# A change to a kernel

A Trainium2 kernel in Tile. Each change is traced through the code before it is run; then its result is given, and at the end why.

## The inputs

From the reference program:

~~~python
D_MODEL = 2048
BATCH = 1
SEQ = 128
DEPTH = 2
DEC_BATCH = 1
DEC_SEQ = 512
PAST_LEN = 128
GRID_W = 64
WIN_R = 8
WIN_C = 16
Q_BLOCK = 128
EPS = 1e-6
ROPE_BASE = 10000.0
N_EVEN = (DEPTH + 1) // 2
N_ODD = DEPTH // 2
NA_DIM = 128
NA_WIDTH = D_MODEL // 2
NA_HEADS = NA_WIDTH // NA_DIM
MLA_NOPE = 128
MLA_ROPE = 64
MLA_V = 128
MLA_WIDTH = D_MODEL // 2
MLA_HEADS = MLA_WIDTH // MLA_V
MLA_Q_LORA = D_MODEL // 4
MLA_KV_LORA = D_MODEL // 8
EVEN_SPLITS = (NA_WIDTH, NA_WIDTH, NA_WIDTH, NA_WIDTH, MLA_Q_LORA, MLA_KV_LORA, MLA_ROPE, MLA_WIDTH)
EVEN_IN = 4 * NA_WIDTH + MLA_Q_LORA + MLA_KV_LORA + MLA_ROPE + MLA_WIDTH
DIFF_HEADS = 8
DIFF_D = D_MODEL // (2 * DIFF_HEADS)
DIFF_WIDTH = 2 * DIFF_HEADS * DIFF_D
ODD_IN = 4 * DIFF_WIDTH
NA_SCALE = NA_DIM ** -0.5
MLA_SCALE = (MLA_NOPE + MLA_ROPE) ** -0.5
DIFF_SCALE = DIFF_D ** -0.5
kernel_name = 'hybrid_diffusion_na_mla_diffattn_step'
~~~

The reference program's inputs, by name, type and shape:

~~~text
x_prompt: float32 [1, 128, 2048]
x_sample: float32 [1, 512, 2048]
cache_na_k: float32 [1, 1, 128, 8, 128]
cache_na_v: float32 [1, 1, 128, 8, 128]
cache_mla_ckv: float32 [1, 1, 128, 256]
cache_mla_kpe: float32 [1, 1, 128, 64]
cache_diff_k: float32 [1, 1, 128, 8, 256]
cache_diff_v: float32 [1, 1, 128, 8, 256]
c: float32 [1, 2048]
c_ctx: float32 [2048]
w_ada: float32 [2, 2048, 6144]
b_ada: float32 [2, 6144]
g_pre: float32 [2, 2048]
g_post: float32 [2, 2048]
w_in_even: float32 [1, 2048, 5952]
w_out_even: float32 [1, 2048, 2048]
na_rpb: float32 [1, 8, 15, 31]
mla_g_q: float32 [1, 512]
mla_w_uq: float32 [1, 512, 1536]
mla_g_kv: float32 [1, 256]
mla_w_ukv: float32 [1, 256, 2048]
w_in_odd: float32 [1, 2048, 8192]
w_out_odd: float32 [1, 2048, 2048]
diff_lambda: float32 [1, 4, 128]
diff_g: float32 [1, 256]
~~~

## The kernel

This version passes the check below. Parts that the changes do not touch are left out, as marked.

~~~python
import math
from contextlib import ExitStack
import concourse.bass as bass
from concourse import mybir
from concourse._compat import with_exitstack
from concourse.masks import make_identity
F32 = mybir.dt.float32
F32R = mybir.dt.float32r
AF = mybir.ActivationFunctionType
ALU = mybir.AluOpType
AX = mybir.AxisListType
D = 2048
NL = 512
NP = 128
NT = NL + NP
NA, NB = 384, 256
NH = NT // 2
GROUPS = ((0, NH), (NH, NH))
HL, HP = NL // 2, NP // 2
KT = D // 128
EPS = 1e-6
GRID_W = 64
ROWS = NL // GRID_W
NA_HEADS = 8
# ... lines 25 to 35 stand in the diff
NA_KE0 = [16, 0, 0, 0]
NA_MASK0 = [0, 256, 256, 640]
NA_RANGE = [(0, 256), (0, 384), (128, 512), (256, 512)]
@with_exitstack
def model(ctx, tc, i, o):
    nc = tc.nc
    cp = ctx.enter_context(tc.tile_pool(name="const", bufs=1))
    dp = ctx.enter_context(tc.tile_pool(name="dram", bufs=1, space=bass.MemoryType.DRAM))
    def pool(name, **kw):
        return tc.tile_pool(name=name, bufs=1, reuse_waits="tile", **kw)
    def space(stack, name, psum=False):
        return stack.enter_context(pool(name, **({"space": bass.MemoryType.PSUM} if psum else {})))
    banks_, keep, even, odd_ = ExitStack(), ExitStack(), ExitStack(), ExitStack()
    pp = space(banks_, "ps0", True)
    wp, ap = space(keep, "w0"), space(even, "act0")
    start_ = ExitStack()
    ap1, mp_ = space(start_, "act1"), space(start_, "mod0")
    xp = None
    mm = nc.tensor.matmul
    sub = ALU.subtract
    twice = ["pj"]
    def bank(tag):
        return pp.tile([128, 1024 if tag in ("sc", "tr") else 512], F32, tag=tag, bufs=2 if tag in twice else 1, name=tag)
    def cycle(*tags):
        while True:
            for tag in tags:
                t = bank(tag)
                yield t[:, :512]
                if tag in ("sc", "tr"):
                    yield t[:, 512:]
    def half2(t):
        return t.rearrange("p (h n) -> p h n", h=2)
    def hi_lo(src, hi, lo):
        nc.scalar.copy(out=hi, in_=src)
        nc.vector.tensor_tensor(out=lo, in0=src, in1=hi.bitcast(F32), op=sub)
    def load_raw(src, n=1024, parts=1):
# ... lines 72 to 76 left out
    def w_split(src=None, n=1024, raw=None):
# ... lines 78 to 108 left out
    u_dram = [[dp.tile([2, 128, NT], F32, name=f"u{l}_dram{k}") for k in range(KT // 2)] for l in range(2)]
    x1_dram = dp.tile([5, 128, D], F32, name="x1_dram")
    g_dram = [dp.tile([32, 128], F32, name=f"g_dram{l}") for l in range(2)]
    qm_dram = [dp.tile([128, NT], F32, name=f"qm_dram{b}") for b in range(12)]
    cf_dram = [dp.tile([128, NT], F32, name=f"cf_dram{b}") for b in range(7)]
    h_dram = [dp.tile([KT, 128, 2, NH], F32, name=f"h_dram{l}") for l in range(2)]
    pj_dram = [{k: [dp.tile([128, NT], F32, name=f"pj{l}_{k}{b}") for b in range((8, 16)[l])] for k in ("kqvgm", "kqvg")[l]}
# ... lines 116 to 118 left out
    def flat_act():
        return [ap.tile([128, KT * NA], F32R, tag=f"act0{x}", name=f"act0{x}") for x in "hl"]
# ... lines 121 to 126 left out
    def rstd_small(pool, ss, n, width, tag, bufs=2):
# ... lines 128 to 131 left out
        nc.vector.tensor_scalar(out=v, in0=ss, scalar1=1.0 / width, scalar2=EPS, op0=ALU.mult, op1=ALU.add)
        nc.gpsimd.tensor_tensor(out=y, in0=v, in1=nhalf[:, :n], op=ALU.pow)
        nc.vector.tensor_tensor(out=z, in0=y, in1=y, op=ALU.mult)
        nc.vector.tensor_tensor(out=z, in0=z, in1=v, op=ALU.mult)
        nc.vector.tensor_scalar(out=z, in0=z, scalar1=-0.5, scalar2=1.5, op0=ALU.mult, op1=ALU.add)
        nc.vector.tensor_tensor(out=y, in0=y, in1=z, op=ALU.mult)
        return y
    def transpose_to(ps, src, nblk):
        for b in range(nblk):
            nc.tensor.transpose(out=ps[:, b * 128:(b + 1) * 128], in_=src[:, b * 128:(b + 1) * 128], identity=ident)
    def ada(l, chunks, small="ada"):
        ps = bank("ada")
        for x, n in enumerate(chunks):
            for q in range(4):
                raw = mp_.tile([128, 1024], F32, tag="araw", bufs=ARAWB, name="araw")
                nc.sync.dma_start(out=raw, in_=i["wada"][l, n, q])
# ... lines 148 to 154 stand in the diff
        pt = bank(small)
        transpose_to(pt, ad, 4)
        s = mp_.tile([128, 4, 2], F32, tag="ads", bufs=2, name="ads")
        nc.vector.tensor_reduce(out=s, in_=pt[:, :512].rearrange("p (b j m) -> p b m j", b=4, j=4)[:, :, 0:2, :],
                                op=ALU.add, axis=AX.X)
        for x, n in enumerate(chunks):
            k0 = (n % 8) * 2
            dst = (shift, gscale, gate.rearrange("p m k -> p k m"))[n // 8][:, k0:k0 + 2, :]
            nc.vector.tensor_tensor(out=dst, in0=s[:, 2 * x:2 * x + 2], in1=bada[:, l, 2 * n:2 * n + 2, :], op=ALU.add)
            if n >= 16:
                nc.vector.tensor_tensor(out=dst, in0=dst, in1=gpost[:, l, k0:k0 + 2, :], op=ALU.mult)
            elif n >= 8:
                nc.vector.scalar_tensor_tensor(out=dst, in0=dst, scalar=1.0, in1=gpre[:, l, k0:k0 + 2, :],
                                               op0=ALU.add, op1=ALU.mult)
        if chunks[-1] == 23:
            pt = bank(small)
            nc.tensor.transpose(out=pt[:32, :128], in_=gate.rearrange("p m k -> p (m k)"), identity=ident)
            grow = mp_.tile([128, 512], F32, tag="ad", bufs=1, name="grow")[:32, :128]
            nc.scalar.copy(out=grow, in_=pt[:32, :128])
            nc.sync.dma_start(out=g_dram[l], in_=grow)
        yield
    def run(gen):
        for _ in gen:
            pass
    side = iter(())
    def side_step(n=1):
        for _ in range(n):
            next(side, None)
    def passes(hi, lo, ah, al):
        return ((hi, ah), (hi, al), (lo, ah))
    def nat_mms(outs, toks, wh, wl, first, last):
        for (out, opens), (ah, al) in zip(outs, toks):
            for n, (a, w) in enumerate(((ah, wh), (ah, wl), (al, wh))):
                mm(out, lhsT=a, rhs=w, start=(first and n == 0 and opens), stop=(last and n == 2),
                   skip_group_check=True)
    def softmax(pool, src, dst, z, shape3=False):
        m = pool.tile([128, 1], F32, tag="smm", bufs=4, name="smm")
        nc.vector.tensor_reduce(out=m, in_=src, op=ALU.max, axis=AX.XY if shape3 else AX.X, negate=True)
        nc.scalar.activation(out=dst, in_=src, func=AF.Exp, bias=m, accum_out=z)
    def rope(pool, xs, cos, sin, width, out):
        hw = width // 2
        for b in range(0, 128, width):
            for a, c in ((b, b + hw), (b + hw, b)):
                nc.vector.tensor_tensor(out=out[a:a + hw], in0=xs[c:c + hw], in1=sin[c:c + hw], op=ALU.mult)
        nc.vector.tensor_tensor(out=xs, in0=xs, in1=cos, op=ALU.mult)
        nc.vector.tensor_tensor(out=out, in0=out, in1=xs, op=ALU.add)
    act0, spare = first_half()
    act = [act0, [ap1.tile([128, KT, NH], F32R, tag=f"act1{x}", name=f"act1{x}") for x in "hl"]]
    first = ada(0, (0, 8), "po")
    with pool("x") as sp:
        trs = cycle("tr", "sc")
        xt = [sp.tile([128, D], F32, tag="x", bufs=5, name="x") for _ in range(5)]
# ... lines 207 to 210 left out
        for t, x in enumerate(xt):
# ... lines 212 to 217 left out
            nc.vector.tensor_tensor(out=ss, in0=ss2[:, 0:1], in1=ss2[:, 1:2], op=ALU.add)
            r = rstd_small(sp, ss, 1, D, "r")
            dg = mp_.tile([128, 128], F32, tag="dg", bufs=2, name="dg")
            nc.vector.tensor_scalar(out=dg, in0=ident, scalar1=r, scalar2=None, op0=ALU.mult)
            for kb in range(4):
                pt = next(trs)
                for b in range(4):
                    c = (kb * 4 + b) * 128
                    mm(pt[:, b * 128:(b + 1) * 128], lhsT=x[:, c:c + 128], rhs=dg, start=True, stop=True)
                ks = slice(kb * 4, (kb + 1) * 4)
                pt = pt.rearrange("p (k n) -> p k n", k=4)
                if t < 4:
                    hi_lo(pt, *[y[:, ks, (t % 2) * 128:(t % 2 + 1) * 128] for y in act[t // 2]])
# ... lines 231 to 239 stand in the diff
        accs = cycle("pj", "sc", "po", "pj")
        for p in range(8):
            if p == 0:
                run(first)
            ws = [w_split(i["wS"][p, :, 0:1024]), w_split(i["wS"][p, :, 1024:1792], 768)]
            ht = cfp.tile([128, 2, NT], F32, tag="ht", bufs=2, name="ht")
            for kk in range(2):
                k = 2 * p + kk
                for g, (n0, n) in enumerate(GROUPS):
                    for m, sl in ((0, slice(0, HL)), (1, slice(HL, NH))):
                        hk = ht[:, kk, n0 + sl.start:n0 + sl.stop]
                        nc.scalar.activation(out=hk, in_=act[g][0].bitcast(F32)[:, k, sl], func=AF.Identity,
                                             scale=gscale[:, k, m:m + 1], bias=shift[:, k, m:m + 1])
                        nc.vector.scalar_tensor_tensor(out=hk, in0=act[g][1].bitcast(F32)[:, k, sl],
                                                       scalar=gscale[:, k, m:m + 1], in1=hk, op0=ALU.mult, op1=ALU.add)
            ks = slice(2 * p, 2 * p + 2)
            for g, (n0, n) in enumerate(GROUPS):
                hi_lo(ht[:, :, n0:n0 + n], act[g][0][:, ks], act[g][1][:, ks])
            nc.sync.dma_start(out=h_dram[0][ks].rearrange("k p h n -> p k (h n)"), in_=ht)
            if p < 7:
                run(ada(0, (p + 1, 9 + p), "tr"))
            for b in range(7):
                hi, lo = ws[b // 4]
                for g, (n0, n) in enumerate(GROUPS):
                    ps = next(accs)
                    for kk in range(2):
                        c = ((b % 4) * 2 + kk) * 128
                        for x, (w, a) in enumerate(passes(hi, lo, *act[g])):
                            mm(ps[:, :n], lhsT=w[:, c:c + 128], rhs=a[:, 2 * p + kk],
                               start=(kk == 0 and x == 0), stop=(kk == 1 and x == 2))
                    dst = cf[b][:, n0:n0 + n]
                    if p == 0:
                        nc.scalar.copy(out=dst, in_=ps[:, :n])
                    else:
                        nc.vector.tensor_tensor(out=dst, in0=dst, in1=ps[:, :n], op=ALU.add)
# ... lines 275 to 300 left out
    def project_pairs(l, B0, spare, early):
        with pool(f"operands{l}") as sp:
# ... lines 303 to 308 left out
            src = h_dram[l].rearrange("k p h n -> p k h n")
# ... lines 310 to 339 left out
    def products(l, ops, spare, early):
        nonlocal pp
        groups, NE_ = PAIRS[l], NE[l]
        for _ in early:
# ... lines 344 to 347 left out
        with pool(f"str{l}") as sp:
# ... lines 349 to 389 left out
            def rope_steps(xs, kind, b):
# ... lines 391 to 394 left out
                ps = pj_dram[1][kind][b][:, NL:].rearrange("p (h n) -> p h n", h=2)
# ... lines 396 to 404 left out
                scale = DIFF_SCALE if kind == "q" else 1.0
# ... lines 406 to 421 left out
            def store1(kind, b, half, src, add):
                xs = xp.tile([128, NH], F32, tag="xs1", bufs=2, name="xs1")
                if half == 0:
                    nc.scalar.copy(out=xs, in_=src)
                    src = xs
# ... lines 427 to 433 left out
                ps = slice(half * HP, (half + 1) * HP)
# ... lines 435 to 442 left out
            for n in range(n_all):
# ... lines 444 to 447 left out
                r0, b0, r1, b1, _ = groups[g]
                if x == 0:
                    banks = [bank(t)[:, :NH] for t in ("b0", "b1", "pj")]
# ... lines 451 to 454 left out
                product(out, ws.pop(0), ops[PRODUCTS[x]], x in (0, 1, 3) or (is_early and x == 6))
                if x == (2 if is_early else 3):
                    xs = sp.tile([128, 2, NH], F32, tag="xs", name="xs")
                    nc.vector.tensor_tensor(out=xs[:, 0], in0=stash if is_early else out, in1=s_part[0], op=ALU.add)
                if x < 3:
                    nc.scalar.copy(out=s_part[x], in_=out)
                elif x == 4:
                    store1(r1, b1, 1, out, s_part[1])
                elif x == 5:
                    nc.vector.tensor_tensor(out=xs[:, 1], in0=out, in1=s_part[2], op=ALU.add)
                    new = (rope_steps if l else plain_steps)(xs, r0, b0)
                    next(new)
# ... lines 467 to 471 left out
                next(rope, None)
            for _ in rope:
                pass
    xp = space(even, "xs")
    project_pairs(0, act0, spare, early_products(0, act0))
    even.close()
    banks_.close()
    pp = space(banks_, "ps1", True)
    twice[:] = ["sc"]
    mctx = ExitStack()
    mp_ = space(mctx, "mod1")
# ... lines 483 to 494 stand in the diff
    nc.sync.dma_start(out=gkv, in_=i["gkv"])
    ckh = mp.tile([128, 2, 768], F32R, name="ckh")
    ckl = mp.tile([128, 2, 768], F32R, name="ckl")
    kps = mp.tile([128, NT], F32R, name="kps")
    kpf = mp.tile([128, 128], F32, name="kpf")
    nc.sync.dma_start(out=gsub, in_=i["diff_g"])
    nc.vector.tensor_scalar(out=gsub, in0=gsub, scalar1=(1.0 - LAM_INIT) * 0.5, scalar2=None, op0=ALU.mult)
    with pool("lam") as lp:
        lamb = lp.tile([128, 4, 128], F32, name="lamb")
        nc.sync.dma_start(out=lamb, in_=i["lam"].partition_broadcast(128))
        lam2 = lp.tile([128, 2], F32, name="lam2")
        for s in range(2):
            nc.vector.tensor_tensor(out=lamb[:, 2 * s], in0=lamb[:, 2 * s], in1=lamb[:, 2 * s + 1], op=ALU.mult)
            nc.vector.tensor_reduce(out=lam2[:, s:s + 1], in_=lamb[:, 2 * s], op=ALU.add, axis=AX.X)
        nc.scalar.activation(out=lam2, in_=lam2, func=AF.Exp)
        nc.vector.tensor_tensor(out=nlam, in0=lam2[:, 1:2], in1=lam2[:, 0:1], op=sub)
        nc.vector.tensor_scalar(out=nlam, in0=nlam, scalar1=-LAM_INIT, scalar2=None, op0=ALU.add)
    with pool("mla1") as m1:
        rtab = m1.tile([128, 2, NL], F32, name="rtab")
        nc.sync.dma_start(out=rtab, in_=i["rope_mla"])
        cqh = m1.tile([128, 4, NT], F32R, name="cqh")
        cql = m1.tile([128, 4, NT], F32R, name="cql")
        def latent_norm(fs, width, g, emit):
            pss = bank("po")
            acc = m1.tile([128, NT], F32, tag="acc", name="acc")
            nc.scalar.activation(out=acc, in_=fs[0], func=AF.Square)
            for f in fs[1:]:
                sq = m1.tile([128, NT], F32, tag="sq", bufs=1, name="sq")
                nc.scalar.activation(out=sq, in_=f, func=AF.Square)
                nc.vector.tensor_tensor(out=acc, in0=acc, in1=sq, op=ALU.add)
            for t in range(5):
                mm(pss[:, 8 * t:8 * t + 8], lhsT=acc[:, t * 128:(t + 1) * 128], rhs=ones[:, :8],
# ... lines 527 to 541 left out
        def emit_kv(b, f):
            nc.sync.dma_start(out=o["ckvT"][b], in_=f[:, NL:])
            hi_lo(f, ckh[:, b, 128:768], ckl[:, b, 128:768])
        latent_norm(cf[4:6], 256, gkv, emit_kv)
        raw = load_raw(i["ckv_ctxT"], 256).rearrange("p (x c) -> p x c", x=8)
        for b in range(2):
            hi_lo(raw[:, b], ckh[:, b, 0:128], ckl[:, b, 0:128])
        def stack_hi_lo(src, dst):
            nc.scalar.copy(out=dst, in_=src)
            nc.vector.tensor_tensor(out=dst[64:], in0=src[64:], in1=dst[64:].bitcast(F32), op=sub)
        xs = cf[6]
        nc.sync.dma_start(out=o["kpeT"], in_=xs[0:64, NL:])
        nc.vector.tensor_copy(out=kpf, in_=xs[:, NL:])
        rr = m1.tile([128, NT], F32, tag="sq", name="rr")[:, :NL]
        rope(m1, xs[:, :NL], rtab[:, 0], rtab[:, 1], 64, rr)
        stack_hi_lo(rr, kps[:, 128:NT])
        raw = load_raw(i["kpe_ctxT"], 128)
        stack_hi_lo(raw[:, :128], kps[:, 0:128])
        accs = cycle("sc", "po", "tr")
        for c in range(6):
            hi, lo = w_split(i["w_uq"][c])
            for b in range(2):
                blk = 2 * c + b
                xs = cfp.tile([128, NT], F32, tag=f"cf{blk % 4}", name="xs")
                for n0, n in ((0, 384), (384, 256)):
                    ps = next(accs)
                    for k in range(4):
                        w0 = (b * 4 + k) * 128
                        for x, (w, a) in enumerate(passes(hi, lo, cqh, cql)):
                            mm(ps[:, :n], lhsT=w[:, w0:w0 + 128], rhs=a[:, k, n0:n0 + n],
                               start=(k == 0 and x == 0), stop=(k == 3 and x == 2))
                    nc.scalar.activation(out=xs[:, n0:n0 + n], in_=ps[:, :n], func=AF.Copy, scale=MLA_SCALE)
                if blk >= 8:
                    rr = m1.tile([128, NT], F32, tag="sq", name="rr")[:, :NL]
                    rope(m1, xs[:, :NL], rtab[:, 0], rtab[:, 1], 64, rr)
                    nc.sync.dma_start(out=qm_dram[blk][:, :NL], in_=rr)
# ... lines 578 to 588 stand in the diff
        x = {}
        if e2 == 0:
            x["w"] = load_raw(i["w_ukv"][p])
            x["qpp"] = m2.tile([128, 128], F32, tag="qpp", bufs=2, name="qpp")
            nc.sync.dma_start(out=x["qpp"], in_=qm_dram[8 + p][:, NL:])
        x["q"] = load_raw(None)
        nc.sync.dma_start(out=x["q"][:, :NL], in_=qm_dram[hd][:, :NL])
        for h in range(2):
            nc.sync.dma_start(out=x["q"][64 * h:64 * h + 64, NL:], in_=qm_dram[8 + p][rows, :NL])
        x["qp"] = m2.tile([128, 128], F32, tag="qp", bufs=2, name="qp")
        nc.sync.dma_start(out=x["qp"], in_=qm_dram[hd][:, NL:])
# ... lines 600 to 644 stand in the diff
        vs = slice(e2 * 128, e2 * 128 + 128)
        if e2 == 0:
            P["w"] = hi, lo = w_split(raw=x["w"])
            P["qpp"] = x["qpp"]
            bg, sm = bank("sc"), bank("tr")
            outs = [(bg[:, t * 256:(t + 1) * 256], t % 2 == 0) for t in range(4)]
            outs += [(sm[:, :256], True), (sm[:, 256:512], False)]
            for b in range(2):
                toks = [(ckh[:, b, t * 128:(t + 1) * 128], ckl[:, b, t * 128:(t + 1) * 128]) for t in range(6)]
                c = slice(512 + b * 256, 768 + b * 256)
                nat_mms(outs, toks, hi[:, c], lo[:, c], b == 0, b == 1)
            P["v"] = vh, vl = [m2.tile([128, 5, 256], F32R, tag=f"v{n}", name=f"v{n}") for n in "hl"]
            P["vp"] = m2.tile([128, 256], F32, tag="vp", name="vp")
            hi_lo(bg.rearrange("p (t c) -> p t c", t=4), vh[:, 0:4], vl[:, 0:4])
            hi_lo(sm[:, :256], vh[:, 4], vl[:, 4])
            nc.scalar.copy(out=P["vp"], in_=sm[:, 256:512])
        (hi, lo), (vh, vl), vp, qpp = P["w"], P["v"], P["vp"], P["qpp"]
        rows = slice(64 * e2, 64 * e2 + 64)
        qh, ql, qph, qpl = [m2.tile([128, NL], F32R, tag=n, name=n) for n in ("qh", "ql", "qph", "qpl")]
        hi_lo(x["q"][:, :NL], qh, ql)
        hi_lo(x["q"][:, NL:], qph, qpl)
        kh, kl = [m2.tile([128, 768], F32R, tag=n, name=n) for n in ("kh", "kl")]
        kf = m2.tile([128, 128], F32, tag="kf", name="kf")
        ps = half2(bank("sc"))
        for h in range(2):
            for b in range(2):
                w0 = (e2 * 2 + b) * 128
                for n, (w, a) in enumerate(passes(hi[:, w0:w0 + 128], lo[:, w0:w0 + 128], ckh, ckl)):
                    mm(ps[:, h, :384], lhsT=w, rhs=a[:, b, h * 384:(h + 1) * 384], start=(b == 0 and n == 0),
                       stop=(b == 1 and n == 2))
        hi_lo(ps[:, :, :384], half2(kh), half2(kl))
        nc.scalar.copy(out=kf, in_=ps[:, 1, 256:384])
        H = {}
        def unit(t):
            s = {}
            qs = slice(t * 128, (t + 1) * 128)
            def scores():
                ps = half2(bank("sc"))
                seq = [(qh[:, qs], kh), (qh[:, qs], kl), (ql[:, qs], kh), (qph[:, qs], kps), (qpl[:, qs], kps)]
                for h in range(2):
                    for n, (q, k) in enumerate(seq):
                        mm(ps[:, h, :NH], lhsT=q, rhs=k[:, h * NH:(h + 1) * NH], start=(n == 0), stop=(n == 4))
                s["e"] = e = m2.tile([128, NT], F32, tag="e", bufs=3, name="e")
                z = m2.tile([128, 1], F32, tag="z", bufs=4, name="z")
                softmax(m2, ps[:, :, :NH], half2(e), z, True)
                normalised(e, z)
            def turned():
                if t % 2 == 0:
                    H["p"] = [m2.tile([128, 5, 256], F32R, tag=f"pt{n}", name=f"pt{n}") for n in "hl"]
                pt = bank("tr")
                transpose_to(pt, s["e"], 5)
                c = slice((t % 2) * 128, (t % 2 + 1) * 128)
                hi_lo(pt[:, :NT].rearrange("p (t c) -> p t c", t=5), *[y[:, :, c] for y in H["p"]])
            def values():
                if t % 2 == 0:
                    return
                if t == 1:
                    H["po"] = bank("po")
                po = H["po"]
                for b in range(5):
                    for n, (v, pr) in enumerate(passes(vh, vl, *H["p"])):
                        mm(po[:, (t - 1) * 128:(t + 1) * 128], lhsT=v[:, b, vs], rhs=pr[:, b],
                           start=(b == 0 and n == 0), stop=(b == 4 and n == 2))
                if t == 3:
                    gated(po, x["sg"], slice(0, NL))
# ... lines 710 to 799 stand in the diff
    OUT_TILES = ((0, 1, 4), (2, 3))
    def out_tok(a, t):
        c = {0: 0, 1: 128, 4: 256, 2: 0, 3: 128}[t]
        return [x[:, :, c:c + 128] for x in a[t in OUT_TILES[1]]]
    def out_proj(l, korder, x_src, early=None):
        nonlocal wp, ap
        with ExitStack() as octx:
            if l:
                wp, ap = (octx.enter_context(pool(n, side="right")) for n in ("w2", "act2"))
            op = space(octx, f"out{l}")
            ua, act0, gen = [tuple(x.rearrange("p (k n) -> p k n", k=KT) for x in flat_act()), None], None, iter(())
            def load_u(g, k0, per):
# ... lines 812 to 815 left out
                for j in range(0, per, 2):
                    for c, n0, m in ((0, 0, 256), (256, 512, 128)) if g == 0 else ((0, 256, 256),):
                        nc.sync.dma_start(out=rr[:, j:j + 2, c:c + m],
                                          in_=u_dram[l][(k + j) // 2][:, :, n0:n0 + m].rearrange("k p n -> p k n"))
                hi_lo(rr, ua[g][0][:, k:k + per], ua[g][1][:, k:k + per])
            gt = [op.tile([128, D], F32, tag=f"G{m}", name=f"G{m}") for m in range(2)]
            later = []
            for g, tiles in enumerate(OUT_TILES):
                y = op.tile([128, len(tiles), D], F32, tag=f"y{g}", name=f"y{g}")
                ssy = op.tile([128, len(tiles), 4], F32, tag=f"ssy{g}", name=f"ssy{g}")
                for n in range(4):
                    sl = slice(n * 512, (n + 1) * 512)
                    if g == 1 and n == (1 if l == 1 else 3):
                        xt = op.tile([128, 3, D], F32, tag="y0", name="xt")
                        for j, t in enumerate(tiles):
                            nc.sync.dma_start(out=xt[:, j], in_=x_src[t])
                    if n % 2 and not (l == 1 and g == 1 and n == 3):
                        sc = bank("sc")
                        outs = [sc[:, :512], sc[:, 512:]]
# ... lines 835 to 853 left out
                    if g == 0 and n == 0:
                        for m in range(2):
                            src = g_dram[l][16 * m:16 * m + 16].rearrange("(o k) d -> o (k d)", o=1)
                            nc.sync.dma_start(out=gt[m], in_=src.partition_broadcast(128))
                    if g == 0 and n == 1:
                        ua[1] = tuple(op.tile([128, KT, NB], F32R, tag=f"u1{x}", name=f"u1{x}") for x in "hl")
# ... lines 860 to 862 left out
                        junk = op.tile([128, 512], F32, tag="xn", bufs=2, name="junk")
# ... lines 864 to 884 left out
    def finish_tok(l, op, t, y, ssy, x_src, xt=None, act0=None):
# ... lines 886 to 908 left out
        def next_act():
            for h in range(4):
                xn = op.tile([128, 512], F32, tag="xn", bufs=2, name="xn")
# ... lines 912 to 916 left out
                for kk in range(4):
                    k = h * 4 + kk
                    src = pt[:, kk * 128:(kk + 1) * 128]
                    if h % 2:
                        nc.scalar.activation(out=ht[:, kk], in_=src, func=AF.Identity,
                                             scale=gscale[:, k, m:m + 1], bias=shift[:, k, m:m + 1])
# ... lines 923 to 942 left out
    with ExitStack() as ctx1:
# ... lines 944 to 950 left out
        side = (x for n in range(0, 8, 2) for x in ada(1, (16 + n, 17 + n), "ada"))
        LOADED = ("rc0", "rc1", "khl0", "khl1", "qhl0", "qhl1", "rv", "pf", "rcv")
        def dt(shape, name, bufs=1, dtype=F32):
# ... lines 954 to 980 left out
        def start_head(hd, x):
            qk = []
# ... lines 983 to 988 left out
            vh, vl = dt([128, 6, 256], "vh", 2, F32R), dt([128, 6, 256], "vl", 2, F32R)
# ... lines 990 to 1001 left out
        def scores(H, t):
            z = dt([128, 2], "z", 4)
            es = []
            if t == 4:
                ps = bank("po")
                for s in range(2):
                    mm(ps[:, s * 128:(s + 1) * 128], lhsT=H["pf"][:, 2 + s], rhs=H["pf"][:, s], start=True, stop=True)
            for s in range(2):
                e = dt([128, NT], f"e{s}", 3)
                if t == 4:
                    e = e[:, :128]
                    softmax(dpool, ps[:, s * 128:(s + 1) * 128], e, z[:, s:s + 1])
                else:
                    ps = half2(bank("sc"))
                    kh, kl, qh, ql = H["qk"][s]
                    qs = slice(t * 128, (t + 1) * 128)
                    for h in range(2):
                        for n, (q, k) in enumerate(passes(qh, ql, kh, kl)):
                            mm(ps[:, h, :NH], lhsT=q[:, qs], rhs=k[:, h * NH:(h + 1) * NH], start=(n == 0), stop=(n == 2))
                    softmax(dpool, ps[:, :, :NH], half2(e), z[:, s:s + 1], True)
                es.append(e)
            return dict(H=H, t=t, z=z, e=es)
# ... lines 1024 to 1029 left out
        def transposed(u):
            nk = 1 if u["t"] == 4 else 5
# ... lines 1032 to 1035 left out
        def values(u):
            H, t = u["H"], u["t"]
            nk, v0 = (1, 5) if t == 4 else (5, 0)
            po = bank("po")
            for k in range(nk):
                ks = slice(k * 128, (k + 1) * 128)
                for n, (a, v) in enumerate(passes(*u["a"], *H["v"])):
                    mm(po[:, :256], lhsT=a[:, ks], rhs=v[:, v0 + k], start=(k == 0 and n == 0), stop=(k == nk - 1 and n == 2))
            on = H["on"]
            junk = dt([128, 256], "junk", 2)
            nc.scalar.activation(out=junk, in_=po[:, :256], func=AF.Square, accum_out=H["sso"][:, t:t + 1])
            nc.scalar.copy(out=on[:, t], in_=po[:, :256])
            if t == 4:
                r = rstd_small(dpool, H["sso"], 5, 256, "r")
                for t in range(5):
                    nc.vector.tensor_scalar(out=on[:, t], in0=on[:, t], scalar1=r[:, t:t + 1], scalar2=None, op0=ALU.mult)
        def end_head(H):
            for b in range(2):
                pt = bank("tr")
                for t in range(5):
                    nc.tensor.transpose(out=pt[:, t * 128:(t + 1) * 128], in_=H["on"][:, t, b * 128:(b + 1) * 128], identity=ident)
                u = dt([128, NT], "u", 2)
                nc.vector.scalar_tensor_tensor(out=u, in0=pt[:, :NT], scalar=gsub[:, b:b + 1], in1=H["x"]["g"][:, b],
                                               op0=ALU.mult, op1=ALU.mult)
                (nc.gpsimd if H["hd"] == DIFF_HEADS - 1 else nc.sync).dma_start(out=u_dram[1][H["hd"]][b], in_=u)
        raw = load_head(0)
        H = None
        late, ends = [], []
        def step(u=None):
            if late:
                transposed(late[0])
            if u is not None:
                combine(u)
            if ends:
                values(ends.pop(0))
            if late:
                ends.append(late.pop(0))
            if u is not None:
                late.append(u)
        for hd in range(DIFF_HEADS):
            last, H = H, start_head(hd, raw)
            for t in range(5):
                u = scores(H, t)
                if t == 1 and hd + 1 < DIFF_HEADS:
                    raw = load_head(hd + 1)
# ... lines 1081 to 1088 stand in the diff
        run(side)
    twice[:] = ["pj"]
    pp = space(banks_, "ps2", True)
    out_proj(1, list(range(16)), x1_dram)
    banks_.close()
_OUTS = {
    "y": (5, 128, D), "na_kT": (8, 128, 128), "na_v": (128, 1024), "ckvT": (2, 128, 128),
    "kpeT": (64, 128), "diff_kT": (16, 128, 128), "diff_vT": (16, 128, 128),
}
def _rope_tables(np, dims, n_rep):
    half = dims // 4
# ... lines 1100 to 1111 left out
def _na_mask(np):
    out = []
    for b, nk, ke0 in ((0, 32, 16), (1, 48, 0), (3, 32, 0)):
        m = np.full((16, 8, nk, 8), -3.0e38, np.float32)
        for cl in range(16):
            c = 16 * b + cl
            cs = min(max(c - 8, 0), GRID_W - 16)
            for k in range(nk):
                kc = 16 * b + ke0 + k - 16
                if cs <= kc < cs + 16:
                    m[cl, :, k, :] = 0.0
        out.append(m.reshape(128, nk * 8))
# ... lines 1124 to 1127 left out
def _lay(inp, np):
# ... lines 1129 to 1149 left out
    kk = ukv[:, :, :, :, 0].transpose(2, 1, 3, 0, 4).reshape(4, 128, 512)
# ... lines 1151 to 1178 left out
def kernel(**inputs):
# ... lines 1180 to 1197 left out
    na_v = g["na_v"].reshape(1, 1, 128, 8, 128)
# ... lines 1199 to 1203 left out
~~~

## The check

Each version is built for the chip and then run in the instruction-level simulator with its race detector on. The run must end, and the outputs must be finite and agree with the reference within bounds. A version can fail by a data race, a semaphore race, a deadlock, NaN or inf, wrong values, a read of memory that it has not written, or a refusal by the build. The simulator fills memory that was never written with NaN and refuses most reads of bytes that still belong to an earlier tile. Tile gives a tile its slot at its first write; tiles of one tag take their slots in the order in which the code first writes them, while other ready work may be reordered; a deadlock over slots is found when the kernel is built.

## Change 1, to the kernel above

~~~diff
--- before.py
+++ after.py
@@ -25,11 +25,11 @@
 MLA_HEADS = 8
 DIFF_HEADS = 8
 LAM_INIT = 0.8 - 0.6 * math.exp(-0.3 * 1)
-KORDER0 = [b for p in range(4) for b in (8 + 2 * p, 9 + 2 * p, 2 * p, 2 * p + 1)]
+KORDER0 = [b for p in range(4) for b in (2 * p, 2 * p + 1, 8 + 2 * p, 9 + 2 * p)]
 NA_SCALE = 128 ** -0.5
 MLA_SCALE = 192 ** -0.5
 DIFF_SCALE = 128 ** -0.5
-WB, ARAWB = 3, 3
+WB, ARAWB = 3, 5
 NE = (20, 28)
 NE1 = (4, 8)
 NA_WIN = [(0, 2), (0, 3), (1, 3), (2, 2)]
@@ -148,7 +148,7 @@
                 for kk in range(4):
                     mm(ps[32 * kk:32 * kk + 32, x * 256:(x + 1) * 256], lhsT=c_s[:, 4 * q + kk, :],
                        rhs=raw[:, kk * 256:(kk + 1) * 256], start=(q == 0), stop=(q == 3))
-                yield
+            yield
         ad = mp_.tile([128, 512], F32, tag="ad", bufs=1, name="ad")
         nc.scalar.copy(out=ad, in_=ps)
         yield
@@ -231,9 +231,8 @@
                 else:
                     for h in range(2):
                         hi_lo(pt[:, :, h * HP:(h + 1) * HP], *[y[:, ks, HL:] for y in act[h]])
-            if t >= 1:
-                for _ in range(2):
-                    next(first, None)
+            if t >= 2:
+                next(first, None)
     with pool("cf") as cfp:
         cf = [cfp.tile([128, NT], F32, tag=f"cf{b}", name=f"cf{b}") for b in range(7)]
         nc.sync.dma_start(out=gpost, in_=i["gpost"])
@@ -483,12 +482,125 @@
     make_cond()
     side = (x for l, c in [(0, (16 + n, 17 + n)) for n in range(0, 8, 2)] + [(1, (n, 8 + n)) for n in range(8)]
             for x in ada(l, c))
+    na_ = ExitStack()
+    np_ = na_.enter_context(pool("na", side="right"))
+    mask = np_.tile([128, 896], F32, name="mask")
+    nc.sync.dma_start(out=mask, in_=i["na_mask"])
+    def load_na(hd):
+        x = {}
+        x["braw"] = np_.tile([128, 8, 48], F32, tag="braw", bufs=2, name="braw")
+        for kr in range(8):
+            nc.sync.dma_start(out=x["braw"][:, kr, :], in_=bass.AP(
+                i["rpb"].tensor, 64 + hd * 465 + kr * 31 - 16, [[1, 16], [31, 8], [1, 48]]))
+        for name, src, n in (("kc", i["na_kcT"][hd], 128), ("qf", pj_dram[0]["q"][hd], NT), ("kf", pj_dram[0]["k"][hd], NT),
+                             ("vf", pj_dram[0]["v"][hd], NT), ("vc", i["na_vc"][:, hd * 128:(hd + 1) * 128], 128),
+                             ("sg", pj_dram[0]["g"][hd], NT)):
+            x[name] = np_.tile([128, n], F32, tag=name, bufs=2, name=name)
+            nc.sync.dma_start(out=x[name], in_=src)
+        return x
+    def gated(ps, sg, sl):
+        nc.vector.scalar_tensor_tensor(out=sg[:, sl], in0=ps, scalar=0.5, in1=sg[:, sl], op0=ALU.mult, op1=ALU.mult)
+    def normalised(e, z):
+        nc.vector.reciprocal(out=z, in_=z)
+        nc.scalar.activation(out=e, in_=e, func=AF.Copy, scale=z)
+    def prompt_unit(pool_, qk, vp, sg, k):
+        s = {}
+        def scores():
+            ps = bank("sc")
+            for n, (q, kk) in enumerate(qk):
+                mm(ps[:, :128], lhsT=q, rhs=kk, start=(n == 0), stop=(n == len(qk) - 1))
+            s["e"] = e = pool_.tile([128, 128], F32, tag="ep", name="ep")
+            z = pool_.tile([128, 1], F32, tag="z", bufs=4, name="z")
+            softmax(pool_, ps[:, :128], e, z)
+            nc.vector.reciprocal(out=z, in_=z)
+            nc.vector.tensor_scalar(out=e, in0=e, scalar1=z, scalar2=None, op0=ALU.mult)
+        def turned():
+            pt = bank("tr")
+            transpose_to(pt, s["e"], 1)
+            s["t"] = pool_.tile([128, 128], F32, tag="et", name="et")
+            nc.scalar.copy(out=s["t"], in_=pt[:, :128])
+        def values():
+            po = bank("po")
+            mm(po[:, :128], lhsT=vp, rhs=s["t"], start=True, stop=True)
+            gated(po[:, :128], sg, slice(NL, NT))
+            nc.sync.dma_start(out=u_dram[0][k // 2][k % 2], in_=sg)
+        return scores, turned, values
+    def start_na(hd, x):
+        bm = np_.tile([128, 896], F32, tag="bm", name="bm")
+        braw, kc, qf, kf, vf, sg = [x[n] for n in ("braw", "kc", "qf", "kf", "vf", "sg")]
+        for m0, ke0, nk in ((0, 16, 256), (256, 0, 384), (640, 0, 256)):
+            b0 = braw.ap
+            rev = bass.AP(braw.tensor, braw.offset + 7 * 48 + 47 - ke0, [list(b0[0]), [-1, nk // 8], [-48, 8]])
+            nc.vector.tensor_tensor(out=bm[:, m0:m0 + nk].rearrange("p (c r) -> p c r", r=8),
+                                    in0=rev, in1=mask[:, m0:m0 + nk].rearrange("p (c r) -> p c r", r=8), op=ALU.add)
+        nc.scalar.activation(out=qf, in_=qf, func=AF.Copy, scale=NA_SCALE)
+        qh, ql, kh, kl = [np_.tile([128, NL], F32R, tag=n, name=n) for n in ("qh", "ql", "kh", "kl")]
+        hi_lo(qf[:, :NL], qh, ql)
+        hi_lo(kf[:, :NL], kh, kl)
+        vh, vl = [np_.tile([128, 5, 128], F32R, tag=f"v{n}", name=f"v{n}") for n in "hl"]
+        vp = np_.tile([128, 128], F32, tag="vp", bufs=2, name="vp")
+        pt = bank("tr")
+        transpose_to(pt, vf, 5)
+        hi_lo(pt[:, :NL].rearrange("p (t c) -> p t c", t=4), vh[:, 0:4], vl[:, 0:4])
+        nc.scalar.copy(out=vp, in_=pt[:, NL:NT])
+        nc.sync.dma_start(out=o["na_v"][:, hd * 128:(hd + 1) * 128], in_=vp)
+        hi_lo(x["vc"], vh[:, 4], vl[:, 4])
+        H = {}
+        def unit(b):
+            s = {}
+            qs = slice(b * 128, (b + 1) * 128)
+            t0, nt = NA_WIN[b]
+            n = nt * 128
+            def scores():
+                ps = bank("sc")
+                for x, (q, k) in enumerate(passes(qh, ql, kh, kl)):
+                    mm(ps[:, :n], lhsT=q[:, qs], rhs=k[:, t0 * 128:t0 * 128 + n], start=(x == 0), stop=(x == 2))
+                mm(ps[:, 512:640], lhsT=qf[:, qs], rhs=kc, start=True, stop=True)
+                s["e"] = e = np_.tile([128, NL], F32, tag="e", bufs=3, name="e")
+                z = np_.tile([128, 1], F32, tag="z", bufs=4, name="z")
+                nc.vector.tensor_tensor(out=e[:, :n], in0=ps[:, :n], in1=bm[:, NA_MASK0[b]:NA_MASK0[b] + n], op=ALU.add)
+                nc.scalar.copy(out=e[:, n:n + 128], in_=ps[:, 512:640])
+                softmax(np_, e[:, :n + 128], e[:, :n + 128], z)
+                normalised(e[:, :n + 128], z)
+            def turned():
+                if b == 0:
+                    H["p"] = [np_.tile([128, 5, NL], F32R, tag=f"pt{n}", name=f"pt{n}") for n in "hl"]
+                pth, ptl = H["p"]
+                pt = bank("tr")
+                transpose_to(pt, s["e"], nt + 1)
+                hi_lo(pt[:, :n].rearrange("p (t c) -> p t c", t=nt), pth[:, t0:t0 + nt, qs], ptl[:, t0:t0 + nt, qs])
+                hi_lo(pt[:, n:n + 128], pth[:, 4, qs], ptl[:, 4, qs])
+            def values():
+                if b < 3:
+                    return
+                po = bank("po")
+                for t in (4, 0, 1, 2, 3):
+                    lo_, hi_ = (0, NL) if t == 4 else NA_RANGE[t]
+                    for n, (v, pr) in enumerate(passes(vh, vl, *H["p"])):
+                        mm(po[:, lo_:hi_], lhsT=v[:, t], rhs=pr[:, t, lo_:hi_],
+                           start=(t == 4 and n == 0), stop=(t == 3 and n == 2), skip_group_check=True)
+                gated(po, sg, slice(0, NL))
+            return scores, turned, values
+        return [unit(b) for b in range(4)] + [prompt_unit(np_, [(qf[:, NL:], kf[:, NL:])], vp, sg, hd)]
+    late, ends = [], []
+    def even_step(u=None):
+        if u is not None:
+            u[0]()
+        if ends:
+            ends.pop(0)[2]()
+        if late:
+            late[0][1]()
+        if late:
+            ends.append(late.pop(0))
+        if u is not None:
+            late.append(u)
     mp = space(mctx, "mla0")
     pre_ = ExitStack()
     cfp = space(pre_, "cf1")
     cf = [cfp.tile([128, NT], F32, tag=f"cf{b}", name=f"cf{b}") for b in range(7)]
-    for b in range(7):
-        nc.sync.dma_start(out=cf[b], in_=cf_dram[b])
+    for b in (4, 5, 0, 1, 2, 3, 6):
+        nc.gpsimd.dma_start(out=cf[b], in_=cf_dram[b])
+    lead = start_na(0, load_na(0))
     gq = mp.tile([128, 4], F32, name="gq")
     gkv = mp.tile([128, 2], F32, name="gkv")
     nc.sync.dma_start(out=gq, in_=i["gq"])
@@ -578,11 +690,10 @@
                     nc.sync.dma_start(out=qm_dram[blk][:, NL:], in_=xs[:, NL:])
                 else:
                     nc.sync.dma_start(out=qm_dram[blk], in_=xs)
-                side_step()
+            if c < 5:
+                even_step(lead[c])
     pre_.close()
-    m2, np_ = space(mctx, "mla2"), space(mctx, "na")
-    mask = np_.tile([128, 896], F32, name="mask")
-    nc.sync.dma_start(out=mask, in_=i["na_mask"])
+    m2 = space(mctx, "mla2")
     def load_mla(hd):
         p, e2 = hd // 2, hd % 2
         rows = slice(64 * e2, 64 * e2 + 64)
@@ -600,45 +711,6 @@
         x["sg"] = m2.tile([128, NT], F32, tag="sg", bufs=2, name="sg")
         nc.sync.dma_start(out=x["sg"], in_=pj_dram[0]["m"][hd])
         return x
-    def load_na(hd):
-        x = {}
-        x["braw"] = np_.tile([128, 8, 48], F32, tag="braw", bufs=2, name="braw")
-        for kr in range(8):
-            nc.sync.dma_start(out=x["braw"][:, kr, :], in_=bass.AP(
-                i["rpb"].tensor, 64 + hd * 465 + kr * 31 - 16, [[1, 16], [31, 8], [1, 48]]))
-        for name, src, n in (("kc", i["na_kcT"][hd], 128), ("qf", pj_dram[0]["q"][hd], NT), ("kf", pj_dram[0]["k"][hd], NT),
-                             ("vf", pj_dram[0]["v"][hd], NT), ("vc", i["na_vc"][:, hd * 128:(hd + 1) * 128], 128),
-                             ("sg", pj_dram[0]["g"][hd], NT)):
-            x[name] = np_.tile([128, n], F32, tag=name, bufs=2, name=name)
-            nc.sync.dma_start(out=x[name], in_=src)
-        return x
-    def gated(ps, sg, sl):
-        nc.vector.scalar_tensor_tensor(out=sg[:, sl], in0=ps, scalar=0.5, in1=sg[:, sl], op0=ALU.mult, op1=ALU.mult)
-    def normalised(e, z):
-        nc.vector.reciprocal(out=z, in_=z)
-        nc.scalar.activation(out=e, in_=e, func=AF.Copy, scale=z)
-    def prompt_unit(pool_, qk, vp, sg, k):
-        s = {}
-        def scores():
-            ps = bank("sc")
-            for n, (q, kk) in enumerate(qk):
-                mm(ps[:, :128], lhsT=q, rhs=kk, start=(n == 0), stop=(n == len(qk) - 1))
-            s["e"] = e = pool_.tile([128, 128], F32, tag="ep", name="ep")
-            z = pool_.tile([128, 1], F32, tag="z", bufs=4, name="z")
-            softmax(pool_, ps[:, :128], e, z)
-            nc.vector.reciprocal(out=z, in_=z)
-            nc.vector.tensor_scalar(out=e, in0=e, scalar1=z, scalar2=None, op0=ALU.mult)
-        def turned():
-            pt = bank("tr")
-            transpose_to(pt, s["e"], 1)
-            s["t"] = pool_.tile([128, 128], F32, tag="et", name="et")
-            nc.scalar.copy(out=s["t"], in_=pt[:, :128])
-        def values():
-            po = bank("po")
-            mm(po[:, :128], lhsT=vp, rhs=s["t"], start=True, stop=True)
-            gated(po[:, :128], sg, slice(NL, NT))
-            nc.sync.dma_start(out=u_dram[0][k // 2][k % 2], in_=sg)
-        return scores, turned, values
     P = {}
     def start_mla(hd, x):
         e2 = hd % 2
@@ -710,90 +782,24 @@
             return scores, turned, values
         kpf_ = kpf[rows]
         return [unit(t) for t in range(4)] + [prompt_unit(m2, [(x["qp"], kf), (qpp[rows], kpf_)], vp[:, vs], x["sg"], 8 + hd)]
-    def start_na(hd, x):
-        bm = np_.tile([128, 896], F32, tag="bm", name="bm")
-        braw, kc, qf, kf, vf, sg = [x[n] for n in ("braw", "kc", "qf", "kf", "vf", "sg")]
-        for m0, ke0, nk in ((0, 16, 256), (256, 0, 384), (640, 0, 256)):
-            b0 = braw.ap
-            rev = bass.AP(braw.tensor, braw.offset + 7 * 48 + 47 - ke0, [list(b0[0]), [-1, nk // 8], [-48, 8]])
-            nc.vector.tensor_tensor(out=bm[:, m0:m0 + nk].rearrange("p (c r) -> p c r", r=8),
-                                    in0=rev, in1=mask[:, m0:m0 + nk].rearrange("p (c r) -> p c r", r=8), op=ALU.add)
-        nc.scalar.activation(out=qf, in_=qf, func=AF.Copy, scale=NA_SCALE)
-        qh, ql, kh, kl = [np_.tile([128, NL], F32R, tag=n, name=n) for n in ("qh", "ql", "kh", "kl")]
-        hi_lo(qf[:, :NL], qh, ql)
-        hi_lo(kf[:, :NL], kh, kl)
-        vh, vl = [np_.tile([128, 5, 128], F32R, tag=f"v{n}", name=f"v{n}") for n in "hl"]
-        vp = np_.tile([128, 128], F32, tag="vp", bufs=2, name="vp")
-        pt = bank("tr")
-        transpose_to(pt, vf, 5)
-        hi_lo(pt[:, :NL].rearrange("p (t c) -> p t c", t=4), vh[:, 0:4], vl[:, 0:4])
-        nc.scalar.copy(out=vp, in_=pt[:, NL:NT])
-        nc.sync.dma_start(out=o["na_v"][:, hd * 128:(hd + 1) * 128], in_=vp)
-        hi_lo(x["vc"], vh[:, 4], vl[:, 4])
-        H = {}
-        def unit(b):
-            s = {}
-            qs = slice(b * 128, (b + 1) * 128)
-            t0, nt = NA_WIN[b]
-            n = nt * 128
-            def scores():
-                ps = bank("sc")
-                for x, (q, k) in enumerate(passes(qh, ql, kh, kl)):
-                    mm(ps[:, :n], lhsT=q[:, qs], rhs=k[:, t0 * 128:t0 * 128 + n], start=(x == 0), stop=(x == 2))
-                mm(ps[:, 512:640], lhsT=qf[:, qs], rhs=kc, start=True, stop=True)
-                s["e"] = e = np_.tile([128, NL], F32, tag="e", bufs=3, name="e")
-                z = np_.tile([128, 1], F32, tag="z", bufs=4, name="z")
-                nc.vector.tensor_tensor(out=e[:, :n], in0=ps[:, :n], in1=bm[:, NA_MASK0[b]:NA_MASK0[b] + n], op=ALU.add)
-                nc.scalar.copy(out=e[:, n:n + 128], in_=ps[:, 512:640])
-                softmax(np_, e[:, :n + 128], e[:, :n + 128], z)
-                normalised(e[:, :n + 128], z)
-            def turned():
-                if b == 0:
-                    H["p"] = [np_.tile([128, 5, NL], F32R, tag=f"pt{n}", name=f"pt{n}") for n in "hl"]
-                pth, ptl = H["p"]
-                pt = bank("tr")
-                transpose_to(pt, s["e"], nt + 1)
-                hi_lo(pt[:, :n].rearrange("p (t c) -> p t c", t=nt), pth[:, t0:t0 + nt, qs], ptl[:, t0:t0 + nt, qs])
-                hi_lo(pt[:, n:n + 128], pth[:, 4, qs], ptl[:, 4, qs])
-            def values():
-                if b < 3:
-                    return
-                po = bank("po")
-                for t in (4, 0, 1, 2, 3):
-                    lo_, hi_ = (0, NL) if t == 4 else NA_RANGE[t]
-                    for n, (v, pr) in enumerate(passes(vh, vl, *H["p"])):
-                        mm(po[:, lo_:hi_], lhsT=v[:, t], rhs=pr[:, t, lo_:hi_],
-                           start=(t == 4 and n == 0), stop=(t == 3 and n == 2), skip_group_check=True)
-                gated(po, sg, slice(0, NL))
-            return scores, turned, values
-        return [unit(b) for b in range(4)] + [prompt_unit(np_, [(qf[:, NL:], kf[:, NL:])], vp, sg, hd)]
-    late, ends = [], []
-    def even_step(u=None):
-        if u is not None:
-            u[0]()
-        if late:
-            late[0][1]()
-        if ends:
-            ends.pop(0)[2]()
-        if late:
-            ends.append(late.pop(0))
-        if u is not None:
-            late.append(u)
-    loads = [(load_mla(0), load_na(0))]
+    loads = [(load_mla(0), load_na(1))]
     n_unit = 0
     for hd in range(8):
         xm, xn = loads.pop()
-        for t, units in enumerate(zip(start_mla(hd, xm), start_na(hd, xn))):
+        for t, units in enumerate(zip(start_mla(hd, xm), start_na(hd + 1, xn) if hd < 7 else [None] * 5)):
             if t == 1 and hd < 7:
-                loads.append((load_mla(hd + 1), load_na(hd + 1)))
+                loads.append((load_mla(hd + 1), load_na(hd + 2) if hd < 6 else None))
             for u in units:
-                even_step(u)
-                side_step(1 + n_unit % 2)
-                n_unit += 1
+                if u is not None:
+                    even_step(u)
+                    if n_unit % 5 < 4:
+                        side_step()
+                    n_unit += 1
     even_step()
     even_step()
     run(side)
     mctx.close()
+    na_.close()
     banks_.close()
     twice[:] = ["pj"]
     pp = space(banks_, "ps2", True)
@@ -1081,8 +1087,8 @@
                 step(u)
                 if t == 3 and last:
                     end_head(last)
-                if hd:
-                    side_step(1 + (t == 4))
+                if hd and t % 2 == 0:
+                    side_step()
         step()
         step()
         end_head(H)
~~~

### Trace

1. The diff, hunk by hunk.
 - Constants: `KORDER0` puts NA blocks before MLA blocks in each group of four. `ARAWB` goes from 3 to 5 (tag `araw`, 4 KiB a slot).
 - `ada`: `yield` moves out of the `q` loop, so there is one per chunk.
 - x loop: `next(first)` runs once a trip from t=2.
 - Even layer: the `na` pool, `mask`, `load_na`, `prompt_unit`, `start_na` and `even_step` move ahead of `mla0`. The pool is opened with `side="right"`, and `even_step` now does `values` before `turned`. `cf` loads move to `nc.gpsimd` in a new order, and `lead = start_na(0, load_na(0))` is added.
 - `w_uq` loop: `even_step(lead[c])` replaces `side_step()`.
 - Main loop: NA runs one head ahead of MLA and `side` is paced anew. `na_.close()` follows `mctx.close()`.
 - Odd layer: `side_step` runs at even t only.

2. `KORDER0`. Both orders list 0..15 once, in even/odd pairs. `load_u` reads `u_dram[l][(k + j) // 2]` and writes `ua[g][0][:, k:k + per]`, so the index k labels both sides. The lines that pair weights with `korder` (812 to 815, 835 to 853, and parts of `_lay`) are left out. Nothing printed depends on the order.

3. `ada` yields. Two chunks give 2, plus one after the `ad` copy and one at the end, so 4 a generator. For `first`, t=2,3,4 consume both chunks and the copy of `ps` into `ad`. At p=0 `run(first)` starts at `pt = bank("po")`. Can that collide with `accs`? `accs` has only been created as a generator then, so it has taken no bank. The writes of `shift` and `gscale` are issued before the activations that read them. This closes.

4. `side` counts. Even layer: 4+8 = 12 generators give 48 yields. Units are 8·5 MLA plus 7·5 NA = 75, of which `n_unit % 5 < 4` steps 60. `run(side)` still ends it. Odd layer: 4 generators give 16 yields, with 7·3 = 21 steps available. Do layer-1 `shift`/`gscale` writes overtake layer-0 readers? The printed layer-0 readers are in the p loop, long before. The `ada` bank is requested twice in one generator, and `nc.scalar.copy(out=ad, in_=ps)` is the last read of the first before the second is written.

5. Names. `lead` runs after `gated`, `normalised`, `prompt_unit`, `mask` and `even_step` are defined. `load_na` reads `pj_dram[0]`, filled in `project_pairs(0, ...)`, and DRAM tiles carry tracked dependencies. `gated` and `normalised` are still defined before `start_mla` needs them. No moved line uses `m2` or `mp`.

6. `cf` through `nc.gpsimd.dma_start`. It is a plain F32 copy from DRAM to SBUF, with no transpose; the Trainium skill's DMA page allows plain copies on the software path. All seven `cf_dram[b]` are loaded. Readers wait on the tiles, not on queue order. Closed.

7. PSUM tags in the `w_uq` loop. `ps1` holds sc twice (4 banks), tr (2), po (1) and ada (1): 8 banks, all that the PSUM page gives. `accs = cycle("sc", "po", "tr")` yields sc-a, sc-b, po, tr-a, tr-b, four per c. Can a half-used tile be pending while `even_step` asks for the same tag?
 - c=0: sc-a, sc-b, po, tr-a. tr-b is pending. `even_step(lead[0])` calls only `scores`, which takes sc; `late` and `ends` are empty, so tr is not touched.
 - c=1: tr-b, sc-a, sc-b, po. Then scores n1 and turned n0 take sc and a finished tr.
 - c=2: tr-a, tr-b, sc-a, sc-b. Then scores n2, turned n1.
 - c=3: po, tr-a, tr-b, sc-a. sc-b is pending. Scores n3 takes the other sc slot, turned n2 takes tr.
 - c=4: sc-b, po, tr-a, tr-b. Then n4 scores, values n2 returns on `if b < 3`, turned n3.
 - c=5: sc-a, sc-b, po, tr-a, with no lead.
 The single-buffered tr is never requested between its halves; at c=3 two sc slots suffice. No cycle.

8. Handover from lead to the main loop. After c=4, `ends=[n3]` and `late=[n4]`. `start_na(1, xn)` then writes new `vh`, `vl` (one slot each) before `values(n3)` of head 0, which reads the old ones, has been emitted. Is this a slot deadlock? The new `vh` copy waits for those matmuls. They need `H["p"]`, written by turned n3 at c=4, and po, whose previous user is the c=5 accumulator evacuated into `xs`. Neither needs the new `vh`, nor the tr tile that `start_na(1)` holds. The matmuls are ready work that may go first. Each closure holds its own `vh`, so the old data is read. `turned(n4)` wants tr after `start_na(1)`, which is later again. The chain is values n3, new `vh`, tr released, turned n4: acyclic.

9. Other one-slot NA tiles at that handover. `bm`, `qh`, `ql`, `kh`, `kl` were last read by scores n0..n3, already emitted. `vp`, `qf`, `kf` and `sg` have two slots. `ep` and `et` are rewritten only when n4 of head 1 comes. New `pth`/`ptl` start in turned n0 of head 1, emitted after values n3. `load_na(2)` comes at t=1: step m0 does values n3 and turned n4, step n0 does values n4, so head 0's `sg` is finished.

10. The `even_step` order. With both streams: step m2 runs values m1, and step n2 runs turned m2, which replaces `H["p"]`. At hd=7 only MLA runs: step m2 does turned m1; step m3 does values m1 then turned m2. The new order is needed here, since turned first would replace `H["p"]` before values m1 read it. Final calls: values m3 and turned m4, then values m4. `late` and `ends` end empty.

11. `H["po"]` with one po slot is held from values m1 to values m3. Between them come n1, n2, which return before `bank("po")`, and m2, which returns on even t. At hd=7 only m2 lies between. Values n3 takes po after `gated(po, ...)` of m3. The order closes.

12. MLA one-slot `vp` at even hd: `start_mla` writes it while values m4 of the previous head is pending. That matmul needs `et`, already written by turned m4, and po, free after values n3. Neither waits on the new `vp`, so it can be scheduled first.

13. Head indices. hd=0 uses `load_na(1)`; hd=5 loads head 7; hd=6 runs `start_na(7)` and appends `None`; hd=7 zips with five `None`, skipped by `if u is not None`. Heads 0..7 each run once, and `u_dram[0]` receives blocks 0..15.

14. Space. `araw` grows by 8 KiB. `na` is about 73 KiB and now shares SBUF with `cf1` (17.5) and `mla1` (about 29), instead of with `mla2` (about 51) only. So the later phase stays the larger, and rises by the 8 KiB. `const`, `w0` and parts of the odd layer are left out, so no total against about 208 KiB can be formed. `side="right"` is already taken by `w2`/`act2`, opened inside `out_proj` after `na_.close()`.

15. Weighing. No race, missing write or lost unit appears. The riskiest new access is the write of `vh`/`vl` in `start_na(1)` ahead of `values(n3)` of head 0; turned n3, issued at c=4, and the free po bank close it. What remains is the unseen SBUF total and the unseen use of `korder`. The forecast is a pass, with a build refusal for space as the main alternative.

Verdict before the run: it passes the check (chance of passing: 78 in 100).

### Result

The version passed the check.

## Why change 1 passed

A near version read memory that it had not written, or went out of bounds:

~~~text
RuntimeError: Attempt to read data for sbuf tensor pth_11573 (id: 1442) accessed memory that's potentially conflicting with
  - pth_11515 (line 765, id: 1434)
~~~

From that version to this one:

~~~diff
--- before.py
+++ after.py
@@ -587,8 +587,8 @@
         if u is not None:
             u[0]()
+        if ends:
+            ends.pop(0)[2]()
         if late:
             late[0][1]()
-        if ends:
-            ends.pop(0)[2]()
         if late:
             ends.append(late.pop(0))
~~~

The place most easily broken is head 7's run of MLA units alone. `H["p"]` is one entry, replaced when `turned` runs at even t, while `values` looks it up only when called. After the change NA runs a head ahead, so at hd = 7 the loop zips with `[None] * 5`.

At step m3, `late` holds m2 and `ends` holds m1. The passing order calls `ends.pop(0)[2]()` first, so values m1 reads the full pair before turned m2 replaces it.

The near version called `late[0][1]()` first. Turned m2 then bound new `pth`/`ptl` tiles and wrote columns 0 to 127 of 256. Values m1 read all 256 through `rhs=pr[:, b]`, and bytes still belonging to the earlier tile were refused: `pth_11573` against `pth_11515`. The message names the tiles, not the head; head 7 is likely, being the only place where MLA units follow each other directly.

The kernel before the change had the old order too. There the NA unit between two MLA units protected it: values m1 ran in step m2, turned m2 in step n2. The rule is from the code, a late lookup in a shared dict, with the checker's rule on earlier-tile bytes. The pass settles nothing on the chip; not run.

The trace in hindsight. The forecast was right. Step 10 decided it: it traced hd = 7, found values m1 before turned m2 at step m3, and said the new order is needed because turned first would replace `H["p"]`. The near version's message fits that.

Step 4 undercounts: a generator for chunks (22, 23) requests the `ada` bank a third time, under `if chunks[-1] == 23:`. That closes the same way, since the `nc.vector.tensor_reduce` reads the second bank before the third is written. The recount agrees: 48 yields against 60 steps in the even layer, 16 against 21 in the odd layer, 8 PSUM banks, and about 73 KiB for `na`.

Step 2 rested on left-out lines for the `KORDER0` pairing, and step 14 could not form the SBUF total. The pass settles both for the checker: the pairing gives right values, and the build finds space. It also settles that the handover in step 8 builds without a slot deadlock.

To carry over. When a change lets units of one stream follow each other without the other stream between them, trace each deferred call that looks up a shared dict entry, and check that it runs before the call that rebinds the entry.
